# A change to a kernel

A Trainium2 kernel in raw Bass. Each change is traced through the code before it is run; then its result is given, and at the end why.

## The inputs

From the reference program:

~~~python
D_MODEL = 1024
BATCH = 1
SEQ = 256
DEPTH = 1
N_BRANCH = 4
BRANCH_W = D_MODEL // 4
POOL_WINDOWS = (2, 4, 8, 16)
POOL_GROUPS = len(POOL_WINDOWS)
POOL_GW = BRANCH_W // POOL_GROUPS
SG_HEADS = 4
SG_CHUNK = 128
SG_HD = BRANCH_W // SG_HEADS
CONV_WIDTH = 31
ATT_HEADS = 4
ATT_HD = BRANCH_W // ATT_HEADS
ATT_BLOCK = 128
COL_SIZES = (
    BRANCH_W,
    2 * BRANCH_W,
    2 * BRANCH_W,
    BRANCH_W,
    BRANCH_W,
    BRANCH_W,
    ATT_HEADS,
    N_BRANCH * D_MODEL,
)
COL_TOTAL = int(sum(COL_SIZES))
COL_SPLITS = tuple(int(i) for i in np.cumsum(COL_SIZES)[:-1])
N_EXPERTS = 64
TOP_K = 6
N_GROUPS = 8
TOPK_GROUPS = 4
EXPERT_FF = 256
SHARED_FF = 256
ROUTE_SCALE = 2.5
MOE_CHUNK = 128
EPS = 1e-6
N_MOD = 6
kernel_name = "hybrid_pool_sgmlp_conformer_fox_moe_adaln"
_drawn_inputs = setup_inputs
def setup_inputs(seed: int = 0) -> dict:
    key = jax.random.key(seed)
    ks = jax.random.split(key, 32)
    f32 = jnp.float32
    n = lambda i, shape: jax.random.normal(ks[i], shape, dtype=f32)
    L, D, E = DEPTH, D_MODEL, N_EXPERTS
    return {
        "x": n(0, (BATCH, SEQ, D)),
        "c": n(1, (BATCH, D)),
        "w_in": n(2, (L, D, COL_TOTAL)) * D ** -0.5,
        "b_f": 3.0 + 0.5 * n(3, (L, ATT_HEADS)),
        "pool_w": n(4, (L, POOL_GROUPS, POOL_GW, POOL_GW)) * POOL_GW ** -0.5,
        "pool_scale": 1.0 + 0.1 * n(5, (L, BRANCH_W)),
        "sg_ln_g": 1.0 + 0.1 * n(6, (L, BRANCH_W)),
        "sg_ln_b": 0.02 * n(7, (L, BRANCH_W)),
        "sg_w": n(8, (L, SG_HEADS, SG_CHUNK, SG_CHUNK)) * (0.5 * SG_CHUNK ** -0.5),
        "sg_b": 1.0 + 0.1 * n(9, (L, SG_HEADS, SG_CHUNK)),
        "conv_w": n(10, (L, CONV_WIDTH, BRANCH_W)) * CONV_WIDTH ** -0.5,
        "conv_b": 0.02 * n(11, (L, BRANCH_W)),
        "conv_ln_g": 1.0 + 0.1 * n(12, (L, BRANCH_W)),
        "conv_ln_b": 0.02 * n(13, (L, BRANCH_W)),
        "w_branch": n(14, (L, N_BRANCH, BRANCH_W, D)) * BRANCH_W ** -0.5,
        "w_out": n(15, (L, D, D)) * D ** -0.5,
        "mix_norm_g": 1.0 + 0.1 * n(16, (L, D)),
        "ffn_norm_g": 1.0 + 0.1 * n(17, (L, D)),
        "ada_w": n(18, (L, D, N_MOD * D)) * (0.5 * D ** -0.5),
        "ada_b": 0.02 * n(19, (L, N_MOD * D)),
        "router_w": n(20, (L, D, E)) * D ** -0.5,
        "router_bias": 0.01 * n(21, (L, E)),
        "exp_w1": n(22, (L, E, D, EXPERT_FF)) * D ** -0.5,
        "exp_w3": n(23, (L, E, D, EXPERT_FF)) * D ** -0.5,
        "exp_w2": n(24, (L, E, EXPERT_FF, D)) * EXPERT_FF ** -0.5,
        "shared_w1": n(25, (L, D, SHARED_FF)) * D ** -0.5,
        "shared_w3": n(26, (L, D, SHARED_FF)) * D ** -0.5,
        "shared_w2": n(27, (L, SHARED_FF, D)) * SHARED_FF ** -0.5,
        "final_norm_g": 1.0 + 0.1 * n(28, (D,)),
    }
def setup_inputs(seed=0):
    import zlib
    import numpy as np
    out = dict(_drawn_inputs(seed))
    spreads = {}
    factors = {'sg_ln_g': 3.095, 'sg_ln_b': 26.535, 'conv_b': 3.527, 'conv_ln_b': 3.761}
    for name, (base, spread) in spreads.items():
        noise = np.random.default_rng([zlib.crc32(name.encode()), seed]).standard_normal(out[name].shape)
        drawn = base * np.exp(spread * noise) if base else spread * noise
        out[name] = __import__('jax').numpy.asarray(drawn.astype(out[name].dtype))
    for name, factor in factors.items():
        out[name] = (out[name] * factor).astype(out[name].dtype)
    return out
~~~

## The kernel

This version passes the check below. Parts that the changes do not touch are left out, as marked.

~~~python
from contextlib import ExitStack
import concourse.bass as bass
from concourse import mybir
F32 = mybir.dt.float32
I32 = mybir.dt.int32
F32R = mybir.dt.float32r
ALU = mybir.AluOpType
ACT = mybir.ActivationFunctionType
AX = mybir.AxisListType.X
P = 128
D = 1024
T = 256
# ... lines 13 to 67 left out
CONST = {"ident": 128, "upper": 128, "strict": 128, "ones": 256,
# ... lines 69 to 86 left out
def decoder_layer(nc, a, out):
    with ExitStack() as ctx:
        def sb(name, shape, dt=F32):
            return ctx.enter_context(nc.sbuf_tensor(name, shape, dt))
# ... lines 91 to 107 left out
        ring = sb("ring", [P, SLOTS, UNIT])
        const_misc = sb("const_misc", [P, C_W + M_W])
        const, misc = const_misc[:, 0:C_W], const_misc[:, C_W:C_W + M_W]
        shared_w2 = const_misc[:, C_W + M_W - UNIT:]
        x_sb = sb("x_sb", [P, TB, D])
        h2_hT = sb("h2_hT", [P, 4 * D])
        hT = h2_hT[:, 2 * D:].rearrange("p (k t) -> p k t", k=KD)
        xg = h2_hT[:, :].rearrange("p (m k s) -> p m k s", m=GROUP, k=KD)
        router = sb("router", [P, KD, E])
        r_bias = sb("r_bias", [P, E])
        part2 = sb("part2", [P, 2, 512])
        ssq = sb("ssq", [P, 8])
        rstd = sb("rstd", [P, 16])
        stats = sb("stats", [P, TB, 6])
        mv = sb("mv", [P, TB, 2])
        need = sb("need", [P, TB])
        wsum = sb("wsum", [P, TB])
        most = sb("most", [P, 3])
        over = sb("over", [P, 3])
        n_pass = sb("n_pass", [P, 1], I32)
        top8 = sb("top8", [P, TB, 8])
# ... lines 129 to 144 left out
        reg3 = sb("reg3", [P, 2 * D])
# ... lines 146 to 149 left out
        reg4 = sb("reg4", [P, 2 * D])
# ... lines 151 to 169 left out
            glu = c6(2, PAD + T)
            conv = c6(2, T)
            sq_c = c6(2, T)
            sig_c = c6(2, T)
            mean_c, rs_c = sig_c[:, 0, :], sig_c[:, 1, :]
            zp = c6(2, PP + T)
            pooled = c6(2, T)
            sig = c6(LAG + 2, 2 * T)
            gb = c6(2 * T)
            logit = sig[:, 0:2, 0:384]
            f_tiles = sig[:, 0, 0:T]
            v_sb = sig[:, 2, :].rearrange("p (b c) -> p b c", b=TB)
            par = early("par", [P, P_W])
            crep = early("crep", [P, KD, 32])
            csig = early("csig", [P, KD])
            cact = early("cact", [P, KD])
            ada_c = early("ada_c", [P, 4, 4])
            a_c = early("a_c", [P, KD])
            s_c = early("s_c", [P, KD])
            nmax = early("nmax", [P, HEADS, 2])
            psum_p = early("psum_p", [P, HEADS, 2])
            rden = early("rden", [P, HEADS, 2])
            fz = sig[0:HEADS, 3:5, :].rearrange("p a t -> p (a t)")[:, 0:3 * T].rearrange("p (r t) -> p r t", r=3)
        y_part = [sb(f"y_part{i}", [P, D], F32R) for i in range(2)]
        take = sb("take", [P, 2, GROUP, TB, 2 * CAP], F32R)
        give = sb("give", [P, 2, P], F32R)
        gate_parts = sb("gate_parts", [P, TB, 2, E], F32R)
        turner = sb("turner", [P, 2, P + 8], F32R)
        turned = const[:, C_AT["inv"]:C_AT["inv"] + 4 * P].rearrange("p (r j s) -> p r j s", r=2, j=2)
        h_part = [sb(f"h_part{i}", [P, TB, KD, P], F32R) for i in range(2)]
        hid_s = router[:, :, :].rearrange("p k e -> p (k e)").rearrange("p (t f) -> p t f", t=TB)
        sc_T = turned[:, 0, :, :]
        def gathered_at(parity, m, k):
            return xg[:, k // 2, k % 2 * GROUP + m, :] if parity else xg[:, m, k % 2 * GROUP + k // 2, :]
# ... lines 204 to 209 stand in the diff
        flat2 = part2[:, :, :].rearrange("p m n -> p (m n)")
        cr = carver(flat2, 2 * 512)
        score, sel, gt, eq = cr(TB, E), cr(TB, E), cr(TB, E), cr(TB, E)
        pre, picked, gates = cr(TB, E), cr(TB, E), cr(TB, E)
        cm = carver(gate_m, D)
        top = cm(TB, GROUPS, 8)
        gs, gt_g, eq_g, pre_g = (cm(TB, GROUPS) for _ in range(4))
        hidT_s = x_sb[:, 0, 0:4 * P].rearrange("p (b j t) -> p b j t", b=TB, j=2)
        spare_half = [gate_m, flat2]
        spare_w1 = scale_f.rearrange("p (k f) -> p k f", f=FF)
        ch = carver(shift_f, D)
        sg1, th, hid = ch(FF), ch(FF), ch(FF)
# ... lines 222 to 228 stand in the diff
        B_SCORE = [0, 1]
        B_SHARED = [7, 4]
        landed = [sem(f"landed{s}") for s in range(SLOTS)]
        w13_landed = [sem(f"w13_landed{r}") for r in range(RING_PAIRS)]
        w13_low = [sem(f"w13_low{r}") for r in range(RING_PAIRS)]
        w13_half = sem("w13_half")
        spare_landed = sem("spare_landed")
        w2_landed = [sem(f"w2_landed{r}") for r in range(RING_PAIRS)]
        w13_used = [sem(f"w13_used{r}") for r in range(RING_PAIRS)]
        w2_used = [sem(f"w2_used{r}") for r in range(RING_PAIRS)]
        names = """x_in const_in par_in misc_in late_in bias_in v_step a_step p_step
            final_in c_sig c_rep x_sq x_var x_rstd xn_done xT_done ada_done ada_read col_done acc_step ac_done h_done
            unit_done g_top f_half f_tiled f_done f_read exp_f cum_done cum_rows  conv_done
            q_done k_done tv_done sigv_done v_var v_rstd vn_done tu_done sigu_done
            sgw_done sg_done sg_y pooled_done pool_mm pool_y zero_done
            csum_done conv_c cvar_done conv_var conv_rstd conv_n conv_sig conv_y
            logits_done logit_done exp_done prob_done pT_done pT_read av_done av_y
            gb_done merged_done branch_done acc_done cast_done cast_read out_mm
            x2_done x2_sq x2_var x2_rstd h2_done h2T_done h2T_read
            part_done rest_done sc_half sc_read sc_mm score_done picked_done rank_done npass_done sh_done sh_sig sh_hid sh_T sh_TT sw2_in
            take_built pair_gates gate_mm slot_gated gathered gath_read first_read sig1_done th_done hid_done turn_done turn_read
            sw2_gated x2_top give_read y0_done y_gated y_top y_low y_high pos_next sum_done x3_sq x3_var x3_rstd last_scaled last_done fin_done stored""".split()
        S = {n: sem(n) for n in names}
        unit_read = [sem(f"unit_read{b}") for b in range(2)]
        def cn(name, lo=0, hi=None):
            at = C_AT[name]
            return const[:, at + lo:at + (CONST[name] if hi is None else hi)]
        def pr(name, lo=0, hi=None):
            at = P_AT[name]
            return par[:, at + lo:at + (PARAM[name] if hi is None else hi)]
        ident = cn("ident")
        def unit(u):
            return ring[:, SLOT[u], :]
        def linker(eng, s):
# ... lines 263 to 281 left out
        def used_up(u):
            kind, i = u
            return {"ada": (S["ada_done"], i + 1) if i < N_EARLY else (S["acc_done"], i - N_EARLY + 1), "mix": (S["unit_done"], i + 1), "gate": (S["unit_done"], 9 + i),
# ... lines 285 to 290 left out
        def _(sp):
            sp.dma_start(x_sb[:, :, :], a["x"][0].rearrange("(b p) d -> p b d", p=P)).then_inc(S["x_in"], 16)
            for u in UNITS:
# ... lines 294 to 296 left out
                dst = unit(u)
                if len(src.shape) == 3:
                    dst = dst.rearrange("p (k n) -> p k n", k=src.shape[1])
                sp.dma_start(dst, src).then_inc(landed[SLOT[u]], 16)
            def load_13(r, e, w, it, cols=slice(0, UNIT)):
                sp.dma_start(ring[:, 6 * r + 2 * e + w, cols],
                             w13_src[w][bass.ds(it * (2 * RING_PAIRS) + (2 * r + e), 1), :, cols].rearrange("e p n -> (e p) n"))\
                  .then_inc(w13_low[r] if cols == LOW else w13_landed[r], 16)
            def load_2(r, e, it):
                sp.dma_start(ring[:, 6 * r + 4 + e, :],
                             w2_src[bass.ds(it * (2 * RING_PAIRS) + (2 * r + e), 1)].rearrange("e p n -> (e p) n"))\
# ... lines 308 to 330 left out
            for r in range(RING_PAIRS):
# ... lines 332 to 335 left out
                if r:
                    sp.wait_ge(S["acc_done"], N_GATE)
# ... lines 338 to 354 left out
            passes = sp.value_load(n_pass[0:1, 0:1], min_val=1, max_val=MAX_PASS)
            with sp.Fori(BODIES - 1, passes * BODIES) as b:
                load_body(b, b % BODIES)
            sp.wait_ge(w13_used[0], passes * STEPS)
            sp.dma_start(final_g, a["final_norm_g"].rearrange("(o d) -> o d", o=1).partition_broadcast(P)).then_inc(S["final_in"], 16)
            for k in range(4):
                sp.wait_ge(*[(S["fin_done"], k + 1), (S["last_done"], 1)][k == 3])
                tb, hf = 1 - k // 2, k % 2
                sp.dma_start(out[0, tb * P:(tb + 1) * P, hf * 512:(hf + 1) * 512],
                             h2[:, tb, hf * 512:(hf + 1) * 512]).then_inc(S["stored"], 16)
            sp.wait_ge(S["stored"], 64)
        @block.gpsimd
        def _(pool):
            link = linker(pool, S["p_step"])
            link(pool.memset(glu[:, :, 0:PAD], 0.0))
            def fill(t, value, count):
                pool.memset(t, value).then_inc(S["zero_done"], 1)
                pool.wait_ge(S["zero_done"], count)
            fill(zp[:, :, 0:PP], 0.0, 1)
            pool.wait_ge(S["ada_done"], N_EARLY)
            pool.dma_start(misc, a["misc"]).then_inc(S["misc_in"], 16)
            pool.dma_start(const[:, C_EARLY:], a["const"][:, C_EARLY:]).then_inc(S["misc_in"], 16)
            pool.dma_start(router[:, :, :], a["router_w"][0].rearrange("(p k) e -> p k e", k=KD)).then_inc(S["late_in"], 16)
            pool.dma_start(r_bias[:, :], a["router_bias"][0:1, :].partition_broadcast(P)).then_inc(S["late_in"], 16)
            fill(w2s[:, :, 0:PP], 0.0, 2)
            fill(w4s[:, :, 0:PP], 0.0, 3)
            fill(w8s[:, 0:PP], 0.0, 4)
            pool.wait_ge(S["xT_done"], 2 * KD)
            fill(qa[HD:KA, :, :], 1.0, 5)
            fill(ka[HD:KA, :, :], 1.0, 6)
            pool.wait_ge(S["sg_y"], 1)
            pool.wait_ge(S["pool_mm"], 1)
            pool.dma_start(shared_w2, a["shared_w2"][0].rearrange("(p j) d -> p (j d)", j=2)).then_inc(S["sw2_in"], 16)
            pool.wait_ge(S["pT_done"], HEADS)
            pool.wait_ge(S["av_done"], 1)
# ... lines 390 to 395 stand in the diff
        @block.scalar
        def _(act):
            link = linker(act, S["a_step"])
            act.dma_start(par[:, :], a["par"]).then_inc(S["par_in"], 16)
            act.dma_start(const[:, 0:C_EARLY], a["const"][:, 0:C_EARLY]).then_inc(S["const_in"], 16)
            act.wait_ge(S["par_in"], 16)
            act.activation(csig[:, :], pr("c"), ACT.Sigmoid).then_inc(S["c_sig"], 1)
            act.wait_ge(S["x_in"], 16)
            for tb in range(TB):
                link(act.activation(junk[:, :], x_sb[:, tb, :], ACT.Square, accum_out=ssq[:, tb:tb + 1]))
            act.activation(ssq[:, 2:4], ssq[:, 0:2], ACT.Copy, scale=1.0 / D).then_inc(S["x_sq"], 1)
            act.wait_ge(S["x_var"], 1)
            act.activation(rstd[:, 2:4], rstd[:, 0:2], ACT.Sqrt).then_inc(S["x_rstd"], 1)
            for i in range(4):
                act.wait_ge(S["ada_done"], 2 * i + 2)
                act.activation(part[:, i, :], bank[i][:, :], ACT.Copy).then_inc(S["ada_read"], 1)
                if i % 2:
                    act.wait_ge(S["xT_done"], 2 * KD)
                    act.wait_ge(S["ac_done"], i + 1)
                    for k in (2 * i, 2 * i + 1):
                        act.activation(hT[:, k, :], bank[4 + k // 2][:, (k % 2) * 256:(k % 2 + 1) * 256], ACT.Identity,
                                       bias=s_c[:, k:k + 1], scale=a_c[:, k:k + 1]).then_inc(S["h_done"], 1)
            def read_unit(i):
                act.wait_ge(S["unit_done"], i + 1)
            def ub(i):
                return bank[B_UNIT[i % 2]]
            read_unit(0)
            act.activation(sig_c[:, 0, :], bank[B_UNIT_0[0]][:, 0:T], ACT.Sigmoid).then_inc(S["g_top"], 1)
            act.activation(sig_c[:, 1, :], bank[B_UNIT_0[1]][:, 0:T], ACT.Sigmoid).then_inc(unit_read[0], 1)
            read_unit(2)
            act.wait_ge(S["f_half"], 1)
            act.activation(f_tiles[:, :], bank[7][:, 0:T], ACT.Copy).then_inc(S["f_tiled"], 1)
            act.wait_ge(S["zero_done"], 6)
            for h in range(HEADS):
# ... lines 430 to 582 left out
        def _(dve):
# ... lines 584 to 611 left out
            for h in range(HEADS):
                dve.tensor_tensor(sgw[:, h, :], sgw[:, h, :], cn("upper"), ALU.mult).then_inc(S["sgw_done"], 1)
# ... lines 614 to 628 left out
            dve.tensor_tensor_scan(fz[:, 0, :], const[0:HEADS, C_AT["ones"]:C_AT["ones"] + T], fz[:, 2, :], 0.0,
# ... lines 630 to 645 left out
            def accumulate(i):
# ... lines 647 to 649 left out
                acc = part2[:, m % 2, :]
                dve.wait_ge(landed[SLOT[u]], 16 * (FILLS[u] + 1))
                if half == 0 and m >= 2:
                    dve.wait_ge(S["cast_done"], m - 1)
# ... lines 654 to 662 left out
                dve.sem_inc(S["acc_done"], 1)
            conv_taps(0, CONV_FIRST)
            def mask_and_max(h):
# ... lines 666 to 668 left out
                dve.tensor_tensor(logit[:, h % 2, :], bank[4 + h][:, 0:384], cn("mask"), ALU.add)\
# ... lines 670 to 711 left out
            inv = cn("inv").rearrange("p (j t) -> p j t", j=2)
# ... lines 713 to 725 left out
            link(dve.tensor_tensor(zu[:, :, :], zu[:, :, :], tu[:, :, :], ALU.mult))
            conv_taps(CONV_FIRST + 4, TAPS)
            dve.wait_ge(S["sg_done"], 1)
            link(dve.tensor_tensor(tu[:, :, :], bank[5][:, :].rearrange("p (j t) -> p j t", j=2), sg_bias[:, :, :], ALU.add))
            dve.tensor_tensor(y[:, 1, :, :], tu[:, :, :], zu[:, :, :], ALU.mult).then_inc(S["sg_y"], 1)
            dve.wait_ge(S["pool_mm"], 1)
            for j in range(2):
                dve.tensor_scalar(y[:, 0, j, :], bank[6][:, j * T:(j + 1) * T], pr("pool_scale", j, j + 1), None, ALU.mult)\
                   .then_inc(S["pool_y"], 1)
            def conv_norm_1():
                dve.wait_ge(S["csum_done"], 1)
                link(dve.tensor_scalar(mean_c[:, :], bank[7][:, 0:T], 1.0 / BW, None, ALU.mult))
                for j in range(2):
                    link(dve.tensor_tensor(conv[:, j, :], conv[:, j, :], mean_c[:, :], ALU.subtract))
                dve.tensor_tensor(sq_c[:, :, :], conv[:, :, :], conv[:, :, :], ALU.mult).then_inc(S["conv_c"], 1)
            def conv_norm_2():
                dve.wait_ge(S["cvar_done"], 1)
                link(dve.tensor_scalar(rs_c[:, :], bank[6][:, 0:T], 1.0 / BW, EPS, ALU.mult, ALU.add))
                dve.reciprocal(rs_c[:, :], rs_c[:, :]).then_inc(S["conv_var"], 1)
            def merge(g):
                dc, n = g // 4, g % 4
                dve.wait_ge(unit_read[g % 2], g // 2 + 5)
                dve.wait_ge(S["branch_done"], g + 1)
                dst = merged[:, 2 * dc:2 * dc + 2, :].rearrange("p k t -> p (k t)")
                o = dst if n == 0 else gb[:, :]
                if n and 3 * dc + n > 1:
                    dve.wait_ge(S["merged_done"], 3 * dc + n - 1)
                dve.tensor_tensor(o, bank[4 + g % 2][:, :], sig[:, g % (LAG + 2), :], ALU.mult).then_inc(S["gb_done"], 1)
                if n:
                    dve.wait_ge(S["gb_done"], g + 1)
                    dve.tensor_tensor(dst, dst, gb[:, :], ALU.add).then_inc(S["merged_done"], 1)
            def cast_out(m):
                cols = slice((m % 2) * 512, (m % 2 + 1) * 512)
                dst = [gate_m, scale_b, shift_f, gate_f][m // 2][:, cols]
# ... lines 760 to 766 stand in the diff
                                                   op0=ALU.add, op1=ALU.mult)
                ins.then_inc(S["cast_read"], 1)
            conv_norm_1()
            accumulate(0)
            conv_norm_2()
            accumulate(1)
            dve.wait_ge(S["conv_rstd"], 1)
            for j in range(2):
                link(dve.tensor_tensor(conv[:, j, :], conv[:, j, :], mean_c[:, :], ALU.mult))
                dve.tensor_scalar(conv[:, j, :], conv[:, j, :], pr("conv_g", j, j + 1), pr("conv_beta", j, j + 1),
                                  ALU.mult, ALU.add).then_inc(S["conv_n"], 1)
            dve.wait_ge(S["conv_sig"], 1)
            dve.tensor_tensor(y[:, 2, :, :], conv[:, :, :], sq_c[:, :, :], ALU.mult).then_inc(S["conv_y"], 1)
            for g in range(N_GATE):
                merge(g)
                if g % 2 and g >= 3:
                    cast_out((g - 3) // 2)
                if g + AHEAD < N_GATE - 2:
                    accumulate(g + AHEAD)
            accumulate(N_GATE - 2)
            accumulate(N_GATE - 1)
            def residual_2(k):
                tb, cols = k // 2, slice((k % 2) * 512, (k % 2 + 1) * 512)
                dve.wait_ge(S["out_mm"], k + 1)
                if k == 0:
                    dve.wait_ge(S["cast_read"], 6)
                if k:
                    dve.wait_ge(S["x2_done"], k)
                link(dve.tensor_tensor(gb[:, :], bank[OUT_BANK[k]][:, :], gate_m[:, cols], ALU.mult))
                dve.tensor_tensor(x_sb[:, tb, cols], x_sb[:, tb, cols], gb[:, :], ALU.add).then_inc(S["x2_done"], 1)
                dve.wait_ge(S["x2_done"], k + 1)
                link(dve.tensor_tensor(h2[:, tb, cols], x_sb[:, tb, cols], scale_f[:, cols], ALU.mult))
            def norm_2(tb):
                dve.wait_ge(S["x2_sq"], 2 * tb + 2)
# ... lines 801 to 817 left out
            def pick(tb, vals, n, k, m_gt, m_eq, m_pre):
# ... lines 819 to 824 left out
                link(dve.tensor_tensor_scan(m_pre, cn("ones", 0, n), m_eq, 0.0, ALU.mult, ALU.add))
# ... lines 826 to 840 left out
                pick(tb, sel[:, tb, :], E, TOPK, picked[:, tb, :], eq[:, tb, :], pre[:, tb, :]).then_inc(S["picked_done"], 1)
            iota = cn("iota").unsqueeze(1).to_broadcast([P, 2, CAP])
            iota_2 = cn("iota").unsqueeze(1).unsqueeze(1).to_broadcast([P, TB, 2, CAP])
            def place(tb):
                dve.wait_ge(S["rank_done"], tb + 1)
                ranks = bank[B_SCORE[tb]][:, 256:256 + 2 * E]
                link(dve.scalar_tensor_tensor(out=pos[:, tb, :], in0=ranks[:, 0:E], scalar=1.0, in1=picked[:, tb, :],
                                              op0=ALU.add, op1=ALU.mult))
                link(dve.tensor_scalar(pos[:, tb, :], pos[:, tb, :], -1.0, None, ALU.add))
                for m in range(GROUP):
                    pp = pos[:, tb, 2 * m:2 * m + 2].unsqueeze(2).to_broadcast([P, 2, CAP])
                    dve.tensor_tensor(take[:, 0, m, tb, :].rearrange("p (e s) -> p e s", e=2), iota, pp, ALU.is_equal)\
                       .then_inc(S["take_built"], 1)
                link(dve.tensor_reduce(most[:, tb:tb + 1], ranks[:, E:2 * E], AX, ALU.max))
            def passes_needed():
                link(dve.tensor_reduce(most[:, 2:3], most[:, 0:2], AX, ALU.max))
                link(dve.tensor_tensor(over[:, :], most[:, 2:3].to_broadcast([P, 3]), cn("thr"), ALU.is_gt))
                link(dve.tensor_reduce(most[:, 2:3], over[:, :], AX, ALU.add))
                dve.tensor_scalar(n_pass[:, :], most[:, 2:3], 1.0, None, ALU.add).then_inc(S["npass_done"], 1)
            def build(m, first, before):
                sl = slice(first, first + 2) if isinstance(first, int) else bass.ds(first, 2)
                if not isinstance(first, int):
                    dve.wait_ge(S["pos_next"], before)
                pp = pos[:, :, sl].unsqueeze(3).to_broadcast([P, TB, 2, CAP])
                dve.tensor_tensor(take[:, m // GROUP, m % GROUP, :, :].rearrange("p t (e s) -> p t e s", e=2), iota_2, pp,
                                  ALU.is_equal).then_inc(S["take_built"], 2)
                dve.wait_ge(S["take_built"], before * 2 + 2)
                dve.tensor_scalar(pos[:, :, sl], pos[:, :, sl], -float(CAP), None, ALU.add).then_inc(S["pos_next"], 1)
            def pair_gates(r, first):
                sl = slice(first, first + 2) if isinstance(first, int) else bass.ds(first, 2)
                dve.tensor_copy(turner[:, r, P:P + 8].rearrange("p (t i e) -> p t i e", t=TB, i=2), gate_parts[:, :, :, sl])\
                   .then_inc(S["pair_gates"], 1)
            def shared_product(tb):
                dve.wait_ge(S["sh_sig"], tb + 1)
                link(dve.tensor_tensor(hid_s[:, tb, :], hid_s[:, tb, :], bank[B_SHARED[tb]][:, 0:FF], ALU.mult))
                dve.tensor_tensor(hid_s[:, tb, :], hid_s[:, tb, :], bank[B_SHARED[tb]][:, FF:2 * FF], ALU.mult)\
                   .then_inc(S["sh_hid"], 1)
            dve.wait_ge(S["late_in"], 32)
            route(0)
            route(1)
            place(0)
            place(1)
            trailing(1)
            passes_needed()
            for k in (1, 3):
                dve.wait_ge(S["gathered"], k + 1)
                dve.tensor_copy(gathered_row(0, k), bank[B_FIRST[1]][:, :].rearrange("p (m s) -> p m s", m=GROUP))\
                   .then_inc(S["first_read"], 1)
            shared_product(0)
            dve.wait_ge(S["take_built"], 2 * GROUP)
            dve.tensor_scalar(pos[:, :, 0:2 * GROUP], pos[:, :, 0:2 * GROUP], -float(CAP), None, ALU.add)\
               .then_inc(S["pos_next"], GROUP)
            for m in range(GROUP, BODY_PAIRS):
                build(m, 2 * m, m)
            link(dve.tensor_tensor(gt[:, :, :], score[:, :, :], picked[:, :, :], ALU.mult))
            link(dve.tensor_reduce(wsum[:, :], gt[:, :, :], AX, ALU.add))
            link(dve.reciprocal(wsum[:, :], wsum[:, :]))
            link(dve.tensor_scalar(wsum[:, :], wsum[:, :], ROUTE_SCALE, None, ALU.mult))
            link(dve.tensor_tensor(gates[:, :, 0:E], gt[:, :, :], wsum[:, :].unsqueeze(2).to_broadcast([P, TB, E]), ALU.mult))
            link(dve.tensor_copy(gate_parts[:, :, 0, :], gates[:, :, :]))
            link(dve.tensor_tensor(gate_parts[:, :, 1, :], gates[:, :, :], gate_parts[:, :, 0, :], ALU.subtract))
            for r in range(2):
                link(dve.tensor_copy(turner[:, r, 0:P], ident))
                pair_gates(r, 2 * r)
            shared_product(1)
            cast_out(7)
            def body(use):
                for m in range(BODY_PAIRS):
                    n = use * BODY_PAIRS + m
                    r = m % 2
                    dve.wait_ge(S["gate_mm"], n + 1)
                    for tb in range(TB):
                        for e in range(2):
                            q, at = slice(CAP * (2 * tb + e), CAP * (2 * tb + e + 1)), P + 4 * tb + e
                            dve.tensor_reduce(slot_gate[q, r:r + 1], bank[B_Y[0]][q, at:at + 3:2], AX, ALU.add)\
                               .then_inc(S["slot_gated"], 1)
# ... lines 917 to 940 left out
            dve.wait_ge(S["cast_read"], 8)
# ... lines 942 to 970 left out
        def _(pe):
            def mm(o, lhsT, rhs, start=True, stop=True):
                return pe.matmul(o, lhsT, rhs, start=start, stop=stop, skip_group_check=True)
# ... lines 974 to 976 left out
            def ada(i):
# ... lines 978 to 980 left out
                for q in range(4):
                    ins = mm(bank[i // 2][32 * q:32 * q + 32, :], crep[:, 4 * (i % 2) + q, :], w[:, q, :], i % 2 == 0, i % 2 == 1)
# ... lines 983 to 988 left out
            def keep_busy(count):
                pe.wait_ge(S["ac_done"], 1)
                for i in range(count):
                    mm(bank[0][:, 256:512], ident, x_sb[:, 0, 0:256])
# ... lines 993 to 1018 left out
            def forget_sum():
                pe.wait_ge(S["f_tiled"], 1)
                mm(bank[7][0:HEADS, T:2 * T], cn("fold_f"), f_tiles[:, :]).then_inc(S["f_done"], 1)
            def channels(i, u, between=None):
                b, w = begin_unit(i, u)
                for m in range(2):
                    if m and between:
                        between()
                    for k in range(KD):
                        ins = mm(b[:, m * T:(m + 1) * T], w[:, k, m * P:(m + 1) * P], hT[:, k, :], k == 0, k == KD - 1)
                ins.then_inc(S["unit_done"], 1)
            def tokens(i, u):
                b, w = begin_unit(i, u)
                for tb in range(TB):
                    for k in range(KD):
                        ins = mm(b[:, tb * BW:(tb + 1) * BW], hT[:, k, tb * P:(tb + 1) * P], w[:, k, :], k == 0, k == KD - 1)
                ins.then_inc(S["unit_done"], 1)
            def logits(h):
                b = bank[4 + h]
                mm(b[:, 0:P], qa[:, h, 0:P], ka[:, h, 0:P])
                mm(b[:, P:P + T], qa[:, h, P:T], ka[:, h, :]).then_inc(S["logits_done"], 1)
# ... lines 1040 to 1046 left out
            for half in range(2):
                if half:
                    pe.wait_ge(S["h_done"], KD)
                for m in range(2):
                    for k in range(half * (KD // 2), (half + 1) * (KD // 2)):
                        ins = mm(bank[B_UNIT_0[m]][:, 0:T], w[:, k, m * P:(m + 1) * P], hT[:, k, :], k == 0, k == KD - 1)
# ... lines 1053 to 1056 left out
            for k in range(KD):
                ins = mm(bank[7][32 * (k % 4):32 * (k % 4) + 32, 0:T], wf[:, k, :], hT[:, k, :], k < 4, k >= 4)
# ... lines 1059 to 1063 left out
            pe.wait_ge(S["cum_rows"], 32)
            for h in range(HEADS):
                logits(h)
            tokens(5, ("mix", 5))
            channels(6, ("mix", 6))
            turn_probs(0)
            turn_probs(1)
            channels(7, ("mix", 7))
            turn_probs(2)
            turn_probs(3)
            def attend():
                pe.wait_ge(unit_read[0], 3)
                for h in range(HEADS):
                    pe.wait_ge(S["pT_read"], HEADS if h == 0 else h + 1)
                    lo, c = 64 * (h % 2), (h // 2) * T
                    vh = slice(h * HD, (h + 1) * HD)
                    mm(bank[4][lo:lo + HD, c:c + P], v_sb[:, 0, vh], probT[:, h, 0:P])
                    mm(bank[4][lo:lo + HD, c + P:c + T], v_sb[:, 0, vh], probT[:, h, P:T], True, False)
                    ins = mm(bank[4][lo:lo + HD, c + P:c + T], v_sb[:, 1, vh], probT[:, h, T:T + P], False, True)
                ins.then_inc(S["av_done"], 1)
            def spatial():
                pe.wait_ge(S["vn_done"], TB)
                pe.wait_ge(S["sgw_done"], HEADS)
                for h in range(HEADS):
                    lo, c = 64 * (h % 2), (h // 2) * T
                    for tb in range(TB):
                        ins = mm(bank[5][lo:lo + HD, c + tb * P:c + (tb + 1) * P], zv[:, tb, h * HD:(h + 1) * HD],
                                 sgw[:, h, :])
                ins.then_inc(S["sg_done"], 1)
            def pool_linear():
                pe.wait_ge(S["pooled_done"], 1)
                for j in range(2):
                    ins = mm(bank[6][:, j * T:(j + 1) * T], pool_w[:, j, :], pooled[:, j, :])
                ins.then_inc(S["pool_mm"], 1)
            def channel_sum(b, src, done):
# ... lines 1099 to 1109 stand in the diff
                if n == 0:
                    ready(("branch", dc))
                if g < 4:
                    pe.wait_ge(*[(S["pool_y"], 2), (S["sg_y"], 1), (S["conv_y"], 1), (S["av_y"], 1)][n])
                if g == 0:
                    pe.wait_ge(S["av_y"], 1)
                if g >= 2:
                    pe.wait_ge(S["gb_done"], g - 1)
                w = unit(("branch", dc)).rearrange("p (n j d) -> p n j d", n=NB, j=2)
                for m in range(2):
                    for j in range(2):
                        ins = mm(b[:, m * T:(m + 1) * T], w[:, n, j, m * P:(m + 1) * P], y[:, n, j, :], j == 0, j == 1)
                ins.then_inc(S["branch_done"], 1)
            for g in range(N_GATE):
                channels(8 + g, ("gate", g))
                if g == 0:
                    attend()
                if g == 1:
                    spatial()
                    pool_linear()
                if g == CONV_AT - 1:
                    pe.wait_ge(S["conv_done"], 2 * TAPS)
                    channel_sum(bank[7], conv, S["csum_done"])
                if g == CONV_AT:
# ... lines 1134 to 1146 stand in the diff
                    for k in range(4):
                        ins = pe.transpose(bank[OUT_BANK[2 * tb + q]][:, k * P:(k + 1) * P],
                                           h2[:, tb, 4 * q + k::KD], ident)
                    ins.then_inc(S["h2T_done"], 1)
            for i in range(4):
                ready(("out", i))
            for k in range(4):
                tb, hf = k // 2, k % 2
                if k == 0:
                    pe.wait_ge(S["conv_var"], 1)
                    pe.wait_ge(S["conv_c"], 1)
                if k == 2:
                    pe.wait_ge(S["gb_done"], N_GATE)
                if k == 3:
                    turn_h2(0)
                for j in range(KD):
                    pe.wait_ge(S["merged_done"], 3 * (j // 2 + 1))
                    w = unit(("out", j // 2))
# ... lines 1165 to 1171 stand in the diff
                    pe.wait_ge(S["late_in"], 32)
                for k in range(0, KD, 2):
                    for c in range(2):
                        ins = mm(bank[B_SCORE[tb]][E * c:E * c + E, 0:P], router[:, k + c, :], hT[:, k + c, tb * P:(tb + 1) * P],
                                 k == 0, k == KD - 2)
                ins.then_inc(S["sc_half"], 1)
            def route_sum(tb):
                pe.wait_ge(S["sc_read"], tb + 1)
                mm(bank[B_SCORE[tb]][:, P:P + E], sc_T[:, tb, 0:P], cn("fold")).then_inc(S["sc_mm"], 1)
            for u in (("sw1", 0), ("sw3", 0)):
                ready(u)
            lo = SLOT[("sw1", 0)]
            sw13 = ring[:, lo:lo + 2, :].rearrange("p w (k f) -> p w k f", k=KD)
            def shared_hidden(tb, first, last):
                for k in range(first, last):
                    ins = mm(bank[B_SHARED[tb]][:, :].rearrange("p (w f) -> p w f", w=2), hT[:, k, tb * P:(tb + 1) * P],
                             sw13[:, :, k, :], k == 0, k == KD - 1)
                if last == KD:
                    ins.then_inc(S["sh_done"], 1)
            def rank(tb):
                pe.wait_ge(S["picked_done"], tb + 1)
                mm(bank[B_SCORE[tb]][:, 256:256 + E], cn("strict"), picked[:, tb, :])
                mm(bank[B_SCORE[tb]][:, 256 + E:256 + 2 * E], cn("ones", 0, P), picked[:, tb, :]).then_inc(S["rank_done"], 1)
            def gather(group, k, to=B_GATH):
                for tb in range(TB):
                    rows = bank[to][:, :].rearrange("p (m t s) -> p m t s", m=GROUP, t=TB)[:, :, tb, :]
                    for i in range(2):
                        ins = mm(rows, h_part[i][:, tb, k, :], take[:, group, :, tb, :], i == 0, i == 1)
                ins.then_inc(S["gathered"], 1)
            route_half(0)
            shared_hidden(0, 0, 1)
            route_sum(0)
            shared_hidden(0, 1, 2)
            turn_h2(1)
# ... lines 1206 to 1226 left out
            def scatter(b, hf, start=False, stop=False):
                for i in range(2):
                    for tb in range(TB):
                        side = slice(2 * CAP * tb, 2 * CAP * (tb + 1))
                        ins = mm(bank[B_OUT[2 * tb + hf]][:, :], give[side, b, :], y_part[i][side, hf * 512:(hf + 1) * 512],
                                 start and i == 0, stop and i == 1)
                return ins
            def pair_turned(before, n, r, parity, gm):
# ... lines 1235 to 1237 left out
                mm(bank[B_Y[0]][:, 0:P + 8], take[:, parity, gm, :, :], turner[:, r, :]).then_inc(S["gate_mm"], 1)
            def body(use):
                for m in range(BODY_PAIRS):
                    n = use * BODY_PAIRS + m
                    first = isinstance(use, int) and n == 0
                    opening = isinstance(use, int) and n == 1
                    r, gm, parity = m % 2, m % GROUP, m // GROUP
                    step = use * (BODY_PAIRS // 2) + m // 2
                    if not first:
                        pe.wait_ge(S["gath_read"], 2 * n + FIRST_READS)
                    spared = isinstance(use, int) and n == SPARE_PAIR
                    halves = m == BODY_PAIRS - 1 or isinstance(use, int) and n == 2
                    late = r == SPARE_PAIR % 2 and not (isinstance(use, int) and n < SPARE_PAIR)
                    if spared:
                        pe.wait_ge(spare_landed, 80)
                    w13 = ring[:, 6 * r:6 * r + 4, :].rearrange("p (e w) (k f) -> p e w k f", e=2, k=KD)
                    for k in range(KD):
                        if k == 0 and halves:
                            pe.wait_ge(w13_low[r], use * 64 + 32 if m == SPARE_PAIR else 64)
                        if k == (KD - 1 if first else KD // 2):
                            pair_turned(not first, n, r, parity, gm)
                        if k == (KD // 2 if halves else 0):
                            pe.wait_ge(w13_landed[r], step * 64 + (16 if late else 64))
                        if first and k == KD // 2:
                            for kk in range(KD // 2, KD):
                                first_gather(kk)
                        if first:
                            pe.wait_ge(S[first_reader[k][0]], first_reader[k][1])
                        for q in range(4):
                            side = slice(CAP * q, CAP * (q + 1))
                            if spared and q % 2 and k >= KD // 2:
                                for half, w_k in ((slice(0, FF), spare_w1[:, k - KD // 2, :]), (slice(FF, 2 * FF), w13[:, 1, 1, k, :])):
                                    ins = mm(bank[B_HID][side, half], gathered_at(parity, gm, k)[:, side], w_k, False, k == KD - 1)
                                continue
                            w_k = spare_w[:, :, k, :] if spared and q % 2 == 0 else w13[:, q % 2, :, k, :]
                            ins = mm(bank[B_HID][side, :].rearrange("p (w f) -> p w f", w=2),
                                     gathered_at(parity, gm, k)[:, side], w_k, k == 0, k == KD - 1)
                        if first and k == KD // 2 - 1:
                            ins.then_inc(w13_half, 1)
                    ins.then_inc(w13_used[r], 1)
                    if gm == 0:
                        pe.wait_ge(S["take_built"], 2 * n + 4 * GROUP)
# ... lines 1280 to 1287 stand in the diff
                        scatter(1 - r, 1, opening)
                    pe.wait_ge(S["hid_done"], n + 1)
                    for j in range(2):
                        ins = pe.transpose(bank[B_HID][:, j * P:(j + 1) * P], hid[:, j::2], ident)
                    ins.then_inc(S["turn_done"], 1)
                    pe.wait_ge(S["gath_read"], 2 * n + (FIRST_READS + 1))
                    gather(1 - parity, 2 * gm + 1)
                    pe.wait_ge(S["turn_read"], n + 1)
                    pe.wait_ge(S["give_read"], n + 1)
                    pe.wait_ge(w2_landed[r], step * 32 + (16 if late else 32))
                    for hf in range(2):
                        for j in range(2):
                            for q in range(4):
                                side = slice(CAP * q, CAP * (q + 1))
                                w2 = spare_half[j] if spared and q % 2 == 0 else ring[:, 6 * r + 4 + q % 2, j * D:(j + 1) * D]
                                ins = mm(bank[B_Y[hf]][side, :], turned[:, r, j, side], w2[:, hf * 512:(hf + 1) * 512], j == 0, j == 1)
                        ins.then_inc(w2_used[r] if hf else S["y0_done"], 1)
            spare_w = spare[:, :, :].rearrange("p w (k f) -> p w k f", k=KD)
            for use in range(SPLIT):
                body(use)
            pe.wait_ge(S["gath_read"], 2 * BODY_PAIRS * SPLIT + FIRST_READS)
            for tb in range(TB):
                for j in range(2):
                    ins = pe.transpose(bank[B_GATH][:, (2 * tb + j) * P:(2 * tb + j + 1) * P], hid_s[:, tb, j::2], ident)
            ins.then_inc(S["sh_T"], 1)
            for k in range(4):
                tb, hf = k // 2, k % 2
                ins = mm(bank[B_OUT[k]][:, :], ident, x_sb[:, tb, hf * 512:(hf + 1) * 512], False, False)
                if k == 0:
                    ins.then_inc(S["x2_top"], 1)
            pe.wait_ge(S["sw2_gated"], 2)
            pe.wait_ge(S["sh_TT"], 1)
            for k in range(4):
                tb, hf = k // 2, k % 2
                for j in range(2):
                    mm(bank[B_OUT[k]][:, :], hidT_s[:, tb, j, :],
# ... lines 1324 to 1334 left out
def constants():
# ... lines 1336 to 1341 left out
    c["ones"][:] = 1
# ... lines 1343 to 1393 left out
~~~

## The check

Each version is built for the chip and then run in the instruction-level simulator with its race detector on. The run must end, and the outputs must be finite and agree with the reference within bounds. A version can fail by a data race, a semaphore race, a deadlock, NaN or inf, wrong values, a read of memory that it has not written, or a refusal by the build. The simulator fills memory that was never written with NaN and refuses most reads of bytes that still belong to an earlier tile.

## Change 1, to the kernel above

~~~diff
--- before.py
+++ after.py
@@ -204,6 +204,7 @@
         def gathered_row(parity, k):
             return xg[:, k // 2, k % 2 * GROUP:(k % 2 + 1) * GROUP, :] if parity else xg[:, :, k % 2 * GROUP + k // 2, :]
         slot_gate = sb("slot_gate", [P, 2])
+        cond = sb("cond", [P, 512])
         spare = sb("spare", [P, 2, UNIT])
         pos = const[:, C_AT["upper"]:C_AT["upper"] + P].rearrange("p (b e) -> p b e", b=TB)
         gb2 = part2[:, 0, :]
@@ -222,7 +223,6 @@
         bank = [ctx.enter_context(nc.psum_tensor(f"bank{i}", [P, 512], F32)) for i in range(8)]
         B_UNIT = [0, 1]
         B_UNIT_0 = [0, 4]
-        B_CAST = [3, 3, 3, 3, 3, 3, 3, 2]
         B_OUT = [0, 1, 2, 3]
         B_GATH, B_HID, B_Y = 4, 5, [6, 7]
         B_FIRST = [6, 3]
@@ -390,6 +390,13 @@
             for dst, v in ((gate_m, 2), (scale_b, 4), (shift_f, 3), (gate_f, 5)):
                 pool.dma_start(dst, a["ada_bp"][0:1, v * D:(v + 1) * D].partition_broadcast(P)).then_inc(S["bias_in"], 16)
             pool.dma_start(scale_f, a["ffn_norm_g"][0:1, :].partition_broadcast(P)).then_inc(S["bias_in"], 16)
+            def cast(m):
+                pool.wait_ge(S["acc_done"], 2 * m + 2)
+                if m:
+                    pool.wait_ge(S["cast_read"], m)
+                pool.partition_all_reduce(cond[:, :], part2[:, m % 2, :], P, bass.bass_isa.ReduceOp.add).then_inc(S["cast_done"], 1)
+            for m in range(8):
+                cast(m)
             pool.wait_ge(S["final_in"], 16)
             pool.wait_ge(S["last_scaled"], 1)
             pool.tensor_tensor(h2[:, 0, 512:D], h2[:, 0, 512:D], final_g[:, 512:D], ALU.mult).then_inc(S["last_done"], 1)
@@ -760,7 +767,7 @@
                 dve.wait_ge(S["cast_done"], m + 1)
                 if m == 0:
                     dve.wait_ge(S["bias_in"], 80)
-                ins = dve.tensor_tensor(dst, bank[B_CAST[m]][:, :], dst, ALU.add)
+                ins = dve.tensor_tensor(dst, cond[:, :], dst, ALU.add)
                 if m // 2 == 1:
                     link(ins)
                     ins = dve.scalar_tensor_tensor(out=scale_f[:, cols], in0=dst, scalar=1.0, in1=scale_f[:, cols],
@@ -1099,11 +1106,6 @@
                 for j in range(2):
                     ins = mm(b[:, 0:T], cn("ones", 0, P), src[:, j, :], j == 0, j == 1)
                 ins.then_inc(done, 1)
-            def cast(m):
-                pe.wait_ge(S["acc_done"], 2 * m + 2)
-                if m:
-                    pe.wait_ge(S["cast_read"], min(m, 6))
-                mm(bank[B_CAST[m]][:, :], cn("ones", 0, P), part2[:, m % 2, :]).then_inc(S["cast_done"], 1)
             def branch(g):
                 dc, n = g // 4, g % 4
                 b = bank[4 + g % 2]
@@ -1134,13 +1136,10 @@
                     pe.wait_ge(S["conv_c"], 1)
                     pe.wait_ge(S["pool_y"], 2)
                     channel_sum(bank[6], sq_c, S["cvar_done"])
-                if g % 2 and g >= 5:
-                    cast((g - 5) // 2)
                 if g >= LAG:
                     branch(g - LAG)
             for g in range(N_GATE - LAG, N_GATE):
                 branch(g)
-            cast(6)
             def turn_h2(tb):
                 pe.wait_ge(S["h2_done"], tb + 1)
                 for q in range(2):
@@ -1165,7 +1164,6 @@
                     ins = mm(bank[OUT_BANK[k]][:, :], merged[:, j, tb * P:(tb + 1) * P],
                              w[:, (j % 2) * D + hf * 512:(j % 2) * D + (hf + 1) * 512], j == 0, j == KD - 1)
                 ins.then_inc(S["out_mm"], 1)
-            cast(7)
             def route_half(tb):
                 pe.wait_ge(S["h2T_read"], 2 * tb + 2)
                 if tb == 0:
@@ -1280,8 +1278,6 @@
                     if first:
                         pe.wait_ge(S["sh_hid"], TB)
                     gather(1 - parity, 2 * gm)
-                    if opening:
-                        pe.wait_ge(S["cast_read"], 8)
                     if not first:
                         scatter(1 - r, 0, opening)
                         pe.wait_ge(S["y_high"], n)
~~~

### Trace

1. The diff in order.
 - SBUF: new `cond` [P, 512] F32, 2 KiB per partition.
 - Banks: `B_CAST` (banks 3 and 2) is removed.
 - Pool: gains `cast(0..7)`, which waits on `acc_done` and `cast_read`, reads `part2[:, m % 2, :]`, writes `cond` and increments `cast_done`.
 - DVE: `cast_out` reads `cond` instead of a bank.
 - PE: loses `cast(m)`, its eight calls and the wait on `cast_read` 8 before the opening scatter.

2. `cond`: who writes it before the first read? `cast_out(m)` has `dve.wait_ge(S["cast_done"], m + 1)`, and only Pool's `cast(m)` raises `cast_done` now. All 128 partitions and 512 columns are written by `partition_all_reduce(cond[:, :], part2[:, m % 2, :], P, ...add)`. Both operands are SBUF F32, so the rule that GpSimd cannot touch PSUM is respected. An all-partition sum delivered to every partition equals the ones-matrix product that it replaces, so the values should agree. The space total cannot be formed, because some allocations and size constants are left out; 2 KiB is a small growth.

3. `cond` is a single buffer; can `cast(m)` overwrite it before it is read? For m = 1 Pool waits `cast_read` >= 1, which `cast_out(0)` raises with its last instruction. For m = 2 or 3, `link(ins)` follows the read and the increment rides on the later instruction. For m = 7 Pool waits `cast_read` >= 7, after `cast_out(6)`. Each write follows the previous read.

4. Does the Pool chain deadlock? `accumulate(0)` and `accumulate(1)` run before the merge loop, which continues with `accumulate(g + AHEAD)` for indices below 14, so AHEAD is 2 if no index is skipped. `cast_out(0)` stands at g = 3, when accumulates 0 to 4 are issued and `cast(0)` needs `acc_done` 2. `cast_out(3)` at g = 9 needs `acc_done` 8 after accumulates 0 to 10. `cast_out(6)` at g = 15 needs `acc_done` 14 and has 14. `accumulate(4)` waits `cast_done` >= 1, and `cast(0)` needs only `acc_done` 2. Accumulate 14 (m = 7) waits `cast_done` 6, which `cast(5)` gives after `cast_read` 5.
 Pool reaches the loop after `sg_y`, `pool_mm`, `pT_done` and `av_done`, raised by PE and DVE in work up to PE's g = 1 and what DVE makes of it, which needs nothing from Pool's casts. The bias DMAs are started before the casts, so `bias_in` 80 can arrive. `cast(7)` needs `acc_done` 16 (accumulates 14 and 15, after the loop) and `cast_read` 7. No cycle appears.

5. Is `part2` rewritten during the loop while Pool reads it? Accumulate for m writes half m % 2 and, for m >= 2, waits `cast_done` >= m - 1, which is completion of `cast(m - 2)`, the last reader of that half. Even the slow read on Pool is covered, since the increment is attached to the reduce itself. This closes up to m = 7.

6. The removed PE waits. `cast(m)` took with it `acc_done` >= 2m + 2 and `cast_read` >= min(m, 6); those guarded banks 3 and 2 and `part2`, and the bank users are gone. The opening wait `cast_read` 8 guarded bank 2 against the scatter with `start`; `cast_out(7)` no longer reads a bank. Other readers of banks 0 and 1, such as `place`, precede the builds whose `take_built` PE awaits at `gm == 0`, value 2n + 4 * GROUP. That part holds on the printed lines.

7. What else uses `part2` after `cast(7)`? `flat2 = part2[...]` is carved as `score, sel, gt, eq`, each TB*E = 2*64 = 128 floats, filling 0..511. Then come `pre` at 512..639, `picked` at 640..767 and `gates` at 768..895. The last three lie in `part2[:, 1, :]`, exactly the half that `cast(7)` reads, as 7 % 2 = 1. Question: does the first write of `pre` or `picked` wait for Pool's read?

8. Before the change, PE issued `cast(7)` after the four `out_mm` groups and before `route_half(0)`. The Trainium skill's TensorE page states that matmuls start and complete in program order, so the `cast(7)` read was finished by the time `sc_half` or `sc_mm` was raised, and every write of the routing followed those. That chain was the protection.

9. After the change `cast(7)` sits on Pool. Its completion is published by its own increment, `cast_done` 8. The printed consumer of 8 is `cast_out(7)`, and DVE issues that after `route(0)`, `route(1)`, `place`, the builds before `body`, the gates and `shared_product(1)`. Before then DVE runs `residual_2(0..3)` with waits on `out_mm`, `x2_done` and `cast_read` 6, the norm, and `pick(...)`, which writes `picked[:, tb, :]` and `pre[:, tb, :]` by `tensor_tensor_scan(m_pre, ...)`. PE's `route_half` waits `h2T_read` and `late_in`, and `route_sum` waits `sc_read`; none descends from `cast(7)`. Pool's next instructions after it wait `final_in`, far later, so no other Pool signal passes to DVE.

10. Can accumulate's own waits help? The last, m = 7, asks `cast_done` 6, and `cast_out(6)` asks 7. Eight is never asked before the routing on the printed lines. Lines 801 to 840 are partly left out, but the diff leaves them as they were, and the old program needed no such wait there. Pool's read and DVE's writes of `pre`, `picked` and later `gates` (`link(dve.tensor_tensor(gates[:, :, 0:E], ...))`) are therefore unordered.

11. The other half: `cast(6)` reads `part2[:, 0, :]`, and later users (`score`, `sel`) follow `cast_out(6)`, which waits `cast_done` 7 on DVE. Writers on ACT would come after PE work derived from DVE's later steps. That half closes.

12. Weighing: the value path, the single buffer and the wait counts hold, and no hang was found. The unordered pair is Pool's `cast(7)` read of `part2[:, 1, :]` against DVE's routing writes into the same bytes. The race detector should report it whatever the timing, ahead of any wrong sum in `gate_f`'s second half. The remaining doubts are a hidden wait and the build's view of the reduce. The forecast is a data race.

Verdict before the run: it fails with a data race (chance of passing: 12 in 100).

### Result

The version failed with a data race.

~~~text
RaceCondition: Single-core race (core 0)
WRITE(part2) without proper synchronization with prior op READ(part2) which is Pool instruction #30, but this WRITE is only synchronized with Pool instructions through #29.
Prior Instruction I-706 :  PL PartitionAllReduce wait:S[cast_read]>=7 out=[dt.float32@cond_set:[[512, 128], [1, 512]]] in=[dt.float32@part2_set+512:[[1024, 128], [1, 512]]] isa_opcode=240 verify=True op_name=PartitionAllReduce _channels=128 _reduce_op=ReduceOp.add  update:S[cast_done]++1
Current Instruction I-2108 : DVE TensorTensor wait:S[v_step]>=69 out=[dt.float32@part2_set+640:[[1024, 128], [1, 64]]] in=[dt.float32@part2_set+128:[[1024, 128], [1, 64]], dt.float32@top8_set+5:[[16, 128], [0, 64]]] op=AluOpType.is_gt  update:S[v_step]++1
~~~

## Trying a fix

Steps 7 to 9 already found this: Pool instruction #30 is `cast(7)` (`cast_read` >= 7) reading `part2` from 512; the DVE `is_gt` at 640 writes `picked` for block 0. DVE must await `cast_done` 8 before `route(0)`, ahead of every `pre`, `picked` and `gates` write.

~~~diff
--- before.py
+++ after.py
@@ -884,4 +884,5 @@
                    .then_inc(S["sh_hid"], 1)
             dve.wait_ge(S["late_in"], 32)
+            dve.wait_ge(S["cast_done"], 8)
             route(0)
             route(1)
~~~

`cast_done` reaches 8 only when the last reduce has finished reading, so every later DVE write of that half is ordered. `cast(7)` needs `acc_done` 16 and `cast_read` 7, both raised by DVE before this wait, so no cycle arises. No space is added. The remaining risk is a second fault behind the first, such as an ordering that the removed PE waits supplied through a left-out line; a pass is likely. Chance of passing: 85 in 100.

The patched version passed the check.

The pass confirms that the added wait orders the reported pair, without deadlock, in the simulator; the patched version was not run on a chip. It cures the fault and leaves the reduce on Pool. It gives up the overlap of `cast(7)` with the part of `route(0)` that touches only the other half of `part2` or `gate_m`. So the try's "must" is too strict about the place: the wait could instead stand before the printed `pick(tb, sel[:, tb, :], ...)` call in `route`, if the left-out lines before that call write nothing in `part2[:, 1, :]`. That placement was not run.

## Why change 1 failed

A DVE write may reuse bytes that Pool reads only when it is ordered after that read, for instance by a wait on the read's own increment or by a chain of waits that starts from it. The message reports that this order is missing, and the Trainium skill's page "Trainium Architecture — The Big Picture" calls unsynchronized access by several engines to the same memory a real hazard. Before the change, PE's program order ahead of `route_half(0)` protected these bytes. A chip is exposed too: a late reduce could sum routing masks into the second half of `gate_f`. Not run there.

The trace in hindsight. Steps 7 to 10 decided it. One detail of step 9 is false: "writes `picked[:, tb, :]` and `pre[:, tb, :]` by `tensor_tensor_scan(m_pre, ...)`". The scan writes only `pre`; `picked` is written by an `is_gt` TensorTensor. The recounts hold: `acc_done` 14 at g = 15, `cast_done` 6 and 7 as the last values asked before routing on the printed lines. Step 8's claim about every routing write and step 11's about ACT writers rest partly on left-out lines. The pass of the patched version settles, for the simulator, the space for `cond`, the legality and values of the reduce, and the absence of a deadlock.

To carry over. When a read moves from one engine to another, list the later writers of its bytes, aliases included, that were ordered only through the old engine's program order. Check that each is now ordered after the moved read, for instance by a wait on that read's own increment or by a chain of waits that starts from it.
